# Fourier mixing layer: split-table preparation, normed-tile order and stage-two PSUM waits rearranged across PE, ACT and DVE

A Trainium2 kernel in raw Bass, reviewed for correctness before it was run.

## The reference

~~~python
import jax, jax.numpy as jnp
from jax import lax
import numpy as np
D_MODEL = 1024
BATCH = 1
SEQ = 128
DEPTH = 4
DEC_BATCH = 1
DEC_SEQ = 512
PAST_LEN = 128
GRID_W = 64
N_MIXERS = 3
N_HEADS = 16
N_KV_HEADS = 4
HEAD_DIM = D_MODEL // N_HEADS
Q_PER_KV = N_HEADS // N_KV_HEADS
QKV_DIM = (N_HEADS + 2 * N_KV_HEADS) * HEAD_DIM
WINDOW = 128
BLOCK = 128
ROPE_THETA = 10000.0
POOL_WINDOWS = (2, 4, 8, 16)
N_POOL_GROUPS = 4
POOL_GROUP_DIM = D_MODEL // N_POOL_GROUPS
N_FFT_GROUPS = 4
FFT_GROUP_DIM = D_MODEL // N_FFT_GROUPS
D_FF = ((8 * D_MODEL // 3 + 127) // 128) * 128
CONV_W = 3
EPS = 1e-6
NEG_INF = -1e30
N_ATTN_LAYERS = (DEPTH + 2) // 3
N_POOL_LAYERS = (DEPTH + 1) // 3
N_FFT_LAYERS = DEPTH // 3
kernel_name = 'hybrid_diffusion_prefix_trunk_step'
def rmsnorm(x, g):
    xf = x.astype(jnp.float32)
    y = xf * lax.rsqrt(jnp.mean(xf * xf, axis=-1, keepdims=True) + EPS)
    return (y * g.astype(jnp.float32)).astype(x.dtype)
def ada_mods(cond, w, b):
    cond = cond.reshape(-1, D_MODEL)
    mod = (jax.nn.silu(cond) @ w + b)[:, None, :]
    return jnp.split(mod, 6, axis=-1)
def modulate(h, shift, scale):
    return h * (1 + scale) + shift
def axial_rope(x):
    L = x.shape[1]
    rows_n = L // GRID_W
    rows = jnp.repeat(jnp.arange(rows_n), GRID_W)
    cols = jnp.tile(jnp.arange(GRID_W), rows_n)
    half = HEAD_DIM // 2
    inv_freq = 1.0 / (ROPE_THETA ** (jnp.arange(0, half, 2, dtype=jnp.float32) / half))
    def rot(xp, pos):
        ang = pos.astype(jnp.float32)[:, None] * inv_freq
        cos = jnp.cos(ang)[None, :, None, :]
        sin = jnp.sin(ang)[None, :, None, :]
        x1, x2 = jnp.split(xp.astype(jnp.float32), 2, axis=-1)
        return jnp.concatenate([x1 * cos - x2 * sin, x1 * sin + x2 * cos], axis=-1)
    return jnp.concatenate([rot(x[..., :half], rows), rot(x[..., half:], cols)], axis=-1).astype(x.dtype)
def qkv_proj(h, w_qkv, q_norm, k_norm):
    B, L, _ = h.shape
    q, k, v = jnp.split(h @ w_qkv, [N_HEADS * HEAD_DIM, (N_HEADS + N_KV_HEADS) * HEAD_DIM], axis=-1)
    q = rmsnorm(q.reshape(B, L, N_HEADS, HEAD_DIM), q_norm)
    k = rmsnorm(k.reshape(B, L, N_KV_HEADS, HEAD_DIM), k_norm)
    v = v.reshape(B, L, N_KV_HEADS, HEAD_DIM)
    return q, k, v
def attend_block(qb, keys, values, masks, sink):
    scale = HEAD_DIM ** -0.5
    scores = []
    for kp, mk in zip(keys, masks):
        s = jnp.einsum('bqkgd,bskd->bkgqs', qb, kp).astype(jnp.float32) * scale
        if mk is not None:
            s = jnp.where(mk, s, NEG_INF)
        scores.append(s)
    sink_f = sink.astype(jnp.float32).reshape(1, N_KV_HEADS, Q_PER_KV, 1)
    m = sink_f
    for s in scores:
        m = jnp.maximum(m, jnp.max(s, axis=-1))
    denom = jnp.exp(sink_f - m)
    out = jnp.zeros(qb.shape, jnp.float32)
    for s, vp in zip(scores, values):
        p = jnp.exp(s - m[..., None])
        denom = denom + jnp.sum(p, axis=-1)
        out = out + jnp.einsum('bkgqs,bskd->bqkgd', p.astype(vp.dtype), vp).astype(jnp.float32)
    out = out / jnp.moveaxis(denom, -1, 1)[..., None]
    return out.astype(qb.dtype)
def context_attention(q, k, v, sink):
    B, S = q.shape[:2]
    nqb = S // BLOCK
    qg = jnp.moveaxis(q.reshape(B, nqb, BLOCK, N_KV_HEADS, Q_PER_KV, HEAD_DIM), 1, 0)
    out = lax.map(lambda qb: attend_block(qb, [k], [v], [None], sink), qg)
    return jnp.moveaxis(out, 0, 1).reshape(B, S, N_HEADS * HEAD_DIM)
def latent_attention(q, k, v, ctx_k, ctx_v, sink):
    B, L = q.shape[:2]
    nqb = L // BLOCK
    qg = jnp.moveaxis(q.reshape(B, nqb, BLOCK, N_KV_HEADS, Q_PER_KV, HEAD_DIM), 1, 0)
    pad = ((0, 0), (BLOCK, BLOCK), (0, 0), (0, 0))
    k_pad = jnp.pad(k, pad)
    v_pad = jnp.pad(v, pad)
    qi = jnp.arange(BLOCK)
    sj = jnp.arange(3 * BLOCK)
    band = jnp.abs((sj[None, :] - BLOCK) - qi[:, None]) <= WINDOW
    def one_block(args):
        n, qb = args
        kw = lax.dynamic_slice_in_dim(k_pad, n * BLOCK, 3 * BLOCK, axis=1)
        vw = lax.dynamic_slice_in_dim(v_pad, n * BLOCK, 3 * BLOCK, axis=1)
        kpos = n * BLOCK - BLOCK + sj
        mask = band & ((kpos >= 0) & (kpos < L))[None, :]
        return attend_block(qb, [kw, ctx_k], [vw, ctx_v], [mask, None], sink)
    out = lax.map(one_block, (jnp.arange(nqb), qg))
    return jnp.moveaxis(out, 0, 1).reshape(B, L, N_HEADS * HEAD_DIM)
def pool_mix(h, w, scale):
    B, L, D = h.shape
    hf = h.astype(jnp.float32)
    cs = jnp.concatenate([jnp.zeros((B, 1, D), jnp.float32), jnp.cumsum(hf, axis=1)], axis=1)
    t = jnp.arange(L)
    outs = []
    for g, win in enumerate(POOL_WINDOWS):
        lo = win // 2
        hi = win - lo - 1
        start = jnp.clip(t - lo, 0, L)
        end = jnp.clip(t + hi + 1, 0, L)
        csg = cs[..., g * POOL_GROUP_DIM:(g + 1) * POOL_GROUP_DIM]
        mean = (csg[:, end] - csg[:, start]) / (end - start).astype(jnp.float32)[None, :, None]
        outs.append(mean - hf[..., g * POOL_GROUP_DIM:(g + 1) * POOL_GROUP_DIM])
    pooled = jnp.stack(outs, axis=2).astype(h.dtype)
    mixed = jnp.einsum('blgc,gcd->blgd', pooled, w).reshape(B, L, D)
    return mixed * scale
def fourier_mix(h, w):
    B, L, D = h.shape
    hg = h.astype(jnp.float32).reshape(B, L, N_FFT_GROUPS, FFT_GROUP_DIM)
    f = jnp.fft.fft2(hg, axes=(1, 3), norm='ortho').real
    return f.reshape(B, L, D).astype(h.dtype) @ w
def conv_ffn(h, w_in, conv_w, conv_b, w_out):
    u = h @ w_in
    up = jnp.pad(u, ((0, 0), (1, 1), (0, 0)))
    u = up[:, :-2] * conv_w[0] + up[:, 1:-1] * conv_w[1] + up[:, 2:] * conv_w[2] + conv_b
    gate, val = jnp.split(u, 2, axis=-1)
    return (jax.nn.silu(gate) * val) @ w_out
def trunk(x, cond, ctx_k_cache, ctx_v_cache, weights):
    (norm_mix, norm_ffn, ada_w, ada_b, attn_w_qkv, attn_q_norm, attn_k_norm, attn_sink, attn_w_o,
     pool_w, pool_scale, fnet_w, ffn_w_in, ffn_conv_w, ffn_conv_b, ffn_w_out) = weights
    is_latent = ctx_k_cache is not None
    ks, vs = [], []
    for i in range(DEPTH):
        kind, j = i % N_MIXERS, i // N_MIXERS
        sh1, sc1, g1, sh2, sc2, g2 = ada_mods(cond, ada_w[i], ada_b[i])
        h = modulate(rmsnorm(x, norm_mix[i]), sh1, sc1)
        if kind == 0:
            q, k, v = qkv_proj(h, attn_w_qkv[j], attn_q_norm[j], attn_k_norm[j])
            if is_latent:
                o = latent_attention(axial_rope(q), axial_rope(k), v,
                                     ctx_k_cache[:, j], ctx_v_cache[:, j], attn_sink[j])
            else:
                o = context_attention(q, k, v, attn_sink[j])
                ks.append(k)
                vs.append(v)
            mix = o @ attn_w_o[j]
        elif kind == 1:
            mix = pool_mix(h, pool_w[j], pool_scale[j])
        else:
            mix = fourier_mix(h, fnet_w[j])
        x = x + g1 * mix
        h = modulate(rmsnorm(x, norm_ffn[i]), sh2, sc2)
        x = x + g2 * conv_ffn(h, ffn_w_in[i], ffn_conv_w[i], ffn_conv_b[i], ffn_w_out[i])
    return x, ks, vs
def setup_inputs(seed: int = 0) -> dict:
    key = jax.random.key(seed)
    ks = jax.random.split(key, 24)
    def nrm(k, shape, scale=1.0):
        return jax.random.normal(k, shape, jnp.float32) * scale
    cache_shape = (DEC_BATCH, N_ATTN_LAYERS, PAST_LEN, N_KV_HEADS, HEAD_DIM)
    return {
        'x_prompt': nrm(ks[0], (BATCH, SEQ, D_MODEL)),
        'x_sample': nrm(ks[1], (DEC_BATCH, DEC_SEQ, D_MODEL)),
        'cache_k': nrm(ks[2], cache_shape),
        'cache_v': nrm(ks[3], cache_shape),
        'c': nrm(ks[4], (DEC_BATCH, D_MODEL)),
        'c_ctx': nrm(ks[5], (D_MODEL,)),
        'norm_mix': 1.0 + nrm(ks[6], (DEPTH, D_MODEL), 0.1),
        'norm_ffn': 1.0 + nrm(ks[7], (DEPTH, D_MODEL), 0.1),
        'ada_w': nrm(ks[8], (DEPTH, D_MODEL, 6 * D_MODEL), 0.5 * D_MODEL ** -0.5),
        'ada_b': nrm(ks[9], (DEPTH, 6 * D_MODEL), 0.02),
        'attn_w_qkv': nrm(ks[10], (N_ATTN_LAYERS, D_MODEL, QKV_DIM), D_MODEL ** -0.5),
        'attn_q_norm': 1.0 + nrm(ks[11], (N_ATTN_LAYERS, HEAD_DIM), 0.1),
        'attn_k_norm': 1.0 + nrm(ks[12], (N_ATTN_LAYERS, HEAD_DIM), 0.1),
        'attn_sink': nrm(ks[13], (N_ATTN_LAYERS, N_HEADS)),
        'attn_w_o': nrm(ks[14], (N_ATTN_LAYERS, N_HEADS * HEAD_DIM, D_MODEL), (N_HEADS * HEAD_DIM) ** -0.5),
        'pool_w': nrm(ks[15], (N_POOL_LAYERS, N_POOL_GROUPS, POOL_GROUP_DIM, POOL_GROUP_DIM), POOL_GROUP_DIM ** -0.5),
        'pool_scale': 1.0 + nrm(ks[16], (N_POOL_LAYERS, D_MODEL), 0.1),
        'fnet_w': nrm(ks[17], (N_FFT_LAYERS, D_MODEL, D_MODEL), D_MODEL ** -0.5),
        'ffn_w_in': nrm(ks[18], (DEPTH, D_MODEL, 2 * D_FF), D_MODEL ** -0.5),
        'ffn_conv_w': nrm(ks[19], (DEPTH, CONV_W, 2 * D_FF), CONV_W ** -0.5),
        'ffn_conv_b': nrm(ks[20], (DEPTH, 2 * D_FF), 0.02),
        'ffn_w_out': nrm(ks[21], (DEPTH, D_FF, D_MODEL), D_FF ** -0.5),
    }
def reference(x_prompt, x_sample, cache_k, cache_v, c, c_ctx, norm_mix, norm_ffn, ada_w, ada_b,
              attn_w_qkv, attn_q_norm, attn_k_norm, attn_sink, attn_w_o, pool_w, pool_scale, fnet_w,
              ffn_w_in, ffn_conv_w, ffn_conv_b, ffn_w_out):
    weights = (norm_mix, norm_ffn, ada_w, ada_b, attn_w_qkv, attn_q_norm, attn_k_norm, attn_sink,
               attn_w_o, pool_w, pool_scale, fnet_w, ffn_w_in, ffn_conv_w, ffn_conv_b, ffn_w_out)
    y_prompt, ctx_ks, ctx_vs = trunk(x_prompt, c_ctx, None, None, weights)
    new_cache_k = jnp.stack(ctx_ks, axis=1)
    new_cache_v = jnp.stack(ctx_vs, axis=1)
    y_sample, _, _ = trunk(x_sample, c, cache_k, cache_v, weights)
    return (y_prompt, y_sample, new_cache_k, new_cache_v)
_drawn_inputs = setup_inputs
def setup_inputs(seed=0):
    import zlib
    import numpy as np
    out = dict(_drawn_inputs(seed))
    spreads = {}
    factors = {'cache_k': 3.174, 'attn_q_norm': 8.0, 'attn_sink': 8.0, 'ffn_conv_b': 5.079}
    for name, (base, spread) in spreads.items():
        noise = np.random.default_rng([zlib.crc32(name.encode()), seed]).standard_normal(out[name].shape)
        drawn = base * np.exp(spread * noise) if base else spread * noise
        out[name] = __import__('jax').numpy.asarray(drawn.astype(out[name].dtype))
    for name, factor in factors.items():
        out[name] = (out[name] * factor).astype(out[name].dtype)
    return out
~~~

## The kernel before

This version passed the check below.

Parts that the change does not touch are left out, as marked.

~~~python
from contextlib import ExitStack
import numpy as np
import concourse.bass as bass
from concourse import mybir
F32 = mybir.dt.float32
F32R = mybir.dt.float32r
ALU = mybir.AluOpType
ACT = mybir.ActivationFunctionType
P = 128
D = 1024
KT = D // P
LAT, CTX = 512, 128
LAT0, CTX0 = 1, 514
NT = 642
TAIL = 256
MAIN = NT - TAIL
DEPTH = 4
KINDS = ("attn", "pool", "fnet", "attn")
HD = 64
NHEADS = 16
FCH = 258
FEVEN = FCH + CTX
ONE_BANKS = (7, 0, 1, 2, 3)
P_BANK, Q_BANK, E_BANK = 4, 5, 6
FF = 2816
FT = FF // P
HALF = FT // 2
AW = 256
NCH = 6 * D // AW
CT = AW // P
EPS = 1e-6
NEG = -1e30
WINDOWS = (2, 4, 8, 16)
REACH = 8
POOL_SPAN = [(max(P * b - REACH, 0), min(P * (b + 1) + REACH, LAT)) for b in range(LAT // P)]
POOL_AT = (0, P + REACH, P + REACH, 2 * P + 3 * REACH, 3 * P + 4 * REACH)
POOL_COLS = 4 * P + 4 * REACH
MIX_UNITS = {"attn": 20, "pool": 0, "fnet": 8}
FFN_UNITS = 2 * (2 * HALF + KT)
FIRST_CHUNKS = 2 * D // AW
FIRST_PAIRS = FIRST_CHUNKS // 2
FIRST_BATCHES = FIRST_PAIRS + 1
X_PARTS = ((0, 2), (2, 4), (4, 8))
FIRST_OUTPUT = {39: (0, 1, 2), 40: (3, 4), 41: (5,), 42: (6, 7)}
IDLE_TILES = {"pool": 17, "fnet": 23}
UP_ROWS = 10
DOWN_PAIRS = (8, 6)
HALF_TURNS = UP_ROWS + DOWN_PAIRS[0]
LAYER_TURNS = HALF_TURNS + UP_ROWS + DOWN_PAIRS[1]
SECOND_TILE = UP_ROWS + 2 * DOWN_PAIRS[0]
COND_COLS = 62
ROW_COLS = 32
SHIFT_AT = (0, CTX0 - 1)
SHIFTS = slice(0, CTX0, CTX0 - 1)
UNIT0 = [sum(MIX_UNITS[k] + FFN_UNITS for k in KINDS[:i]) for i in range(DEPTH + 1)]
SQ0 = [sum(2 * KT + (10 if k == "attn" else 0) for k in KINDS[:i]) for i in range(DEPTH)]
RMS0 = [sum(2 + (2 if k == "attn" else 0) for k in KINDS[:i]) for i in range(DEPTH)]
HFREE0 = [(KT - 1) * sum(k != "pool" for k in KINDS[:i]) for i in range(DEPTH)]
STREAMS = ((LAT0, LAT, 0), (CTX0, CTX, 1))
class Chain:
# ... lines 61 to 71 left out
def build(nc, t):
    with ExitStack() as ctx:
        def sb(name, shape, dt=F32, stack=None):
            return (stack or ctx).enter_context(nc.sbuf_tensor(name, shape, dt))
        def sem(name):
            return ctx.enter_context(nc.semaphore(name))
        x = sb("x", [P, KT, NT])
        h = sb("h", [P, KT, 2, NT], F32R)
        h_hi, h_lo = h[:, :, 0, :], h[:, :, 1, :]
        w_raw = [sb(f"w_raw{s}", [P, HALF, P]) for s in range(2)]
        w_hi = [sb(f"w_hi{s}", [P, HALF, P], F32R) for s in range(2)]
# ... lines 83 to 88 left out
        cond_act = sb("cond_act", [P, KT, COND_COLS])
        mods = [sb(f"mods{s}", [P, 48, 2]) for s in range(2)]
        ada_bias = sb("ada_bias", [P, DEPTH, 48, 2])
        gains = sb("gains", [P, DEPTH, 2, KT, 2])
# ... lines 93 to 172 left out
        ps = ctx.enter_context(nc.psum_tensor("ps", [P, 8, 512], F32))
        INV_LAT, INV_CTX = 4, 5
        SUMS = slice(256, 266)
        ADA_APART = ps[:, 6, 0:AW], ps[:, 7, 0:CT * ROW_COLS]
        ADA_SHARED = ps[:, 7, 0:AW], ps[:, 7, AW:AW + CT * ROW_COLS]
# ... lines 178 to 271 left out
        dve_own = sem("dve_own")
        def folds(rows, near, far):
            half = LAT // 2
            return ((rows[:, LAT0:LAT0 + half + 1], near[:, 0:half + 1]),
# ... lines 276 to 303 left out
        COND_CONSTS = ((cond_act, "cond"), (pick, "pick"), (ada_bias, "ada_bias"), (gains, "gains"))
        CONSTS = ((pool_scale, "pool_scale"),
                  (two_heads, "two_heads"), (ident, "ident"),
                  (head_gain, "head_gain"), (sink, "sink"))
        JOINED = ((LAT0, CTX0 - LAT0, 0), (CTX0, CTX, 1))
        N_SETUP = 7
        STAGE_IN = (5, 5, 5, 10)
        TOKEN_BLOCKS = [LAT0 + P * n for n in range(LAT // P)] + [CTX0]
        KEYS = ((128, 384), (0, 384), (0, 384), (128, 384), (128, 256))
        FIRST_KEYS = (0, 0, 1, 2, 4)
        CACHED = (384, 384, 384, 0)
        SPAN = ((128, 512), (0, 512), (0, 512), (0, 384), (128, 256))
        BLOCKS = ((1, 2, 3), (0, 1, 2, 3), (0, 1, 2, 3), (0, 1, 2), (1,))
        WORK = [(nb, tile) for nb in range(5) for tile in range(KT)]
# ... lines 318 to 338 left out
        def _(sp):
            def load_unit(u, par, k, src):
                if not isinstance(u, int) or u >= 2:
                    sp.wait_ge(lo_made, u - 1)
                sp.dma_start(w_raw[par][:, 0:k, :], src).then_inc(raw_in[par], 16)
            def load_units(u0, n):
                for u in range(u0, u0 + n):
                    k, arr, row = units[u]
                    load_unit(u, u % 2, k, arr[row].rearrange("p (k c) -> p k c", k=k))
            def load_chunk(c, par, src):
                if not isinstance(c, int) or c >= 2:
                    sp.wait_ge(ada_mm, c - 1)
                sp.dma_start(ada_w[par][:], src).then_inc(ada_in[par], 16)
            def load_up_row(k, layer, half):
                sp.wait_ge(row_used, turns_in(layer, half) + k + 1)
# ... lines 354 to 368 left out
            for dst, src in COND_CONSTS:
                sp.dma_start(dst[:], t[src]).then_inc(cond_in, 16)
            load_chunk(0, 0, chunk_rows(first_chunk(0)))
            load_units(0, 2)
# ... lines 373 to 378 left out
            for dst, src in CONSTS:
                sp.dma_start(dst[:], t[src]).then_inc(const_in, 16)
            for p in range(4, FIRST_CHUNKS):
                load_first(p)
# ... lines 383 to 386 left out
            for layer, kind in enumerate(KINDS):
# ... lines 388 to 392 left out
                if kind == "attn":
                    for dst, src in ((rope_cos[:], t["rope_cos"]), (rope_sin[:], t["rope_sin"]),
                                     (band[:], t["band"]), (ck[:], t["cache_k"][a]), (cv[:], t["cache_v"][a])):
                        sp.dma_start(dst, src).then_inc(stage_in, 16)
                elif kind == "fnet":
                    sp.dma_start(tab_raw[:, 0:2, :], t["dft"][8:10].rearrange("k p c -> p k c")).then_inc(tab_in[1], 16)
# ... lines 399 to 491 left out
        def _(pe):
            def products(par, kk, b, first, last, plain=False):
                main, wide = ps[:, 2 * par, 0:MAIN], ps[:, 2 * par + 1, :]
                wh, wl = w_hi[par][:, kk, :], w_lo[par][:, kk, :]
# ... lines 496 to 553 left out
            def first_tiles(kk):
                for s in range(2):
                    first_tile(s, kk)
            def block_sums(src, sel, cols, first=True, last=True):
                for tb in range(5):
                    at = TOKEN_BLOCKS[tb]
# ... lines 560 to 574 left out
            def sum_squares(layer, second):
# ... lines 576 to 587 left out
                pe.wait_ge(sq_added, (KT - 1) * (m + 1))
                block_sums(sq[(KT - 1) % 2], ones[:], 1, first=False).then_inc(sum_done, 1)
                keep_warm(3, ps[:, 7, 3 * P:4 * P])
            def sum_heads(layer, i):
# ... lines 592 to 672 left out
            for layer, kind in enumerate(KINDS):
# ... lines 674 to 678 left out
                if kind == "attn":
# ... lines 680 to 784 left out
                    for n in range(13, 20):
                        unit(u0 + n, n % 2, KT, h_tiles, None, (u0 + n) // 2, frees=(n == 19),
                             plain=(n == 19))
                elif kind == "pool":
                    def group_product(n):
                        par, g = n % 2, n // 2
# ... lines 791 to 821 left out
                else:
                    def stage_one(g):
                        pe.wait_ge(hl_made, low_base(layer, False) + 2 * g + 2)
                        for tb in range(5):
                            if g and tb < 4:
                                pe.wait_ge(ab_low, 4 * (g - 1) + tb + 1)
                            elif g:
                                pe.wait_ge(ab_high, 5 * g)
                            at = TOKEN_BLOCKS[tb]
                            for kk in range(2):
                                for n, (hx, tab) in enumerate(((h_hi, tab_hi), (h_hi, tab_lo), (h_lo, tab_hi))):
                                    mm = pe.matmul(ps[:, ONE_BANKS[tb], 0:FCH], hx[:, 2 * g + kk, at:at + P],
                                                   tab[:, kk, :], start=(kk == 0 and n == 0),
                                                   stop=(kk == 1 and n == 2))
                            mm.then_inc(one_done, 1)
                    def stage_two(g):
                        s = g % 2
                        pe.wait_ge(ab_low, 4 * g + 4)
                        pe.wait_ge(ab_high, 5 * g + 5)
                        if g:
                            pe.wait_ge(even_copied, g)
                            pe.wait_ge(folded_made, 2 * g)
                            pe.wait_ge(middle_put, 2 * g)
                        for bank, col, rows, first, part in ((P_BANK, 0, P, 2, 0), (Q_BANK, P, P, 6, P),
                                                             (E_BANK, 2 * P, 1, 2, 0)):
                            pe.matmul(ps[0:rows, bank, FCH:FEVEN], ab_ctx[s][:, col:col + rows],
                                      ctx_tab[:, part:part + P], start=True, stop=True)
                            for tb in range(4):
                                for n, (ab, tab) in enumerate(((ab_hi[s], tab_hi), (ab_hi[s], tab_lo),
                                                               (ab_lo[s], tab_hi))):
                                    mm = pe.matmul(ps[0:rows, bank, 0:FCH], ab[:, tb, col:col + rows],
                                                   tab[:, first + tb, :], start=(tb == 0 and n == 0),
                                                   stop=(tb == 3 and n == 2), skip_group_check=True)
                            mm.then_inc(two_done, 1)
                    pe.wait_ge(tabl_made, 2)
                    stage_one(0)
                    stage_one(1)
                    pe.wait_ge(tabl_made, 10)
                    pe.wait_ge(ctx_tab_in, 16)
                    stage_two(0)
                    stage_one(2)
                    stage_two(1)
                    stage_one(3)
                    stage_two(2)
                    stage_two(3)
                    def folded(kk):
                        pe.wait_ge(fold_low, kk + 1)
                    for n in range(KT):
                        unit(u0 + n, n % 2, KT, h_tiles, folded if n == 0 else None, (u0 + n) // 2,
                             frees=(n == KT - 1), plain=(n == KT - 1))
# ... lines 872 to 896 left out
        def _(act):
# ... lines 898 to 915 left out
            def square_free(layer, second, kk):
# ... lines 917 to 922 left out
                elif m:
                    act.wait_ge(sq_added, (KT - 1) * m)
                    if second and KINDS[layer] == "attn":
                        act.wait_ge(heads_summed, 4 * (layer // 3 + 1))
            def square(kk, src):
                dst = sq_sum if kk == 0 else sq[kk % 2]
                act.activation(dst[:], src, ACT.Square).then_inc(sq_made, 1)
            def square_tile(layer, second, kk):
                if layer == 0 and not second:
# ... lines 932 to 950 left out
            def query_rms(a, b):
# ... lines 952 to 954 left out
                act.activation(q_rms[:, 4 * b:4 * b + 4, 4, :],
                               ps[:, INV_CTX, 0:P].rearrange("p (j r) -> p j r", j=4)[:, :, 0:2],
                               ACT.Copy).then_inc(q_root, 1)
            def gained(layer, second, tiles):
                m = 2 * layer + second
                shift = 24 if second else 0
                for kk in tiles:
# ... lines 962 to 966 left out
                    if second and KINDS[layer] != "pool":
                        if kk < KT - 1:
                            act.wait_ge(h_free, HFREE0[layer] + kk + 1)
                        else:
                            act.wait_ge(unit_done, UNIT0[layer] + MIX_UNITS[KINDS[layer]])
                    if m:
                        act.activation(h_hi[:, kk, SHIFTS], mods[layer % 2][:, shift + kk, :], ACT.Copy)
# ... lines 974 to 976 left out
                    op.then_inc(hh_made, 1)
            def norm(layer, second, first=0):
                m = 2 * layer + second
                if not explicit(layer, second):
                    gained(layer, second, range(first, KT))
                if m:
                    root(rms_base(layer, second), sum_done, m + 1, 1.0 / D, 1)
            def shifted(layer, tiles):
                md = mods[layer % 2]
                for kk in tiles:
# ... lines 987 to 991 left out
                    op.then_inc(hh_made, 1)
            def high_tables(rows):
                for n in rows:
                    act.wait_ge(tab_in[0 if n < 8 else 1], 16)
# ... lines 996 to 1015 left out
            act.wait_ge(ada_done, FIRST_BATCHES)
            act.activation(first_shift[:, :, 0, :], mods[0][:, 0:KT, :], ACT.Copy).then_inc(shift_high, 1)
            act.wait_ge(unit_done, 2)
            act.wait_ge(shift_low, 1)
# ... lines 1020 to 1023 left out
            for layer, kind in enumerate(KINDS):
                u0 = UNIT0[layer]
                norm(layer, False, KT if layer == 0 else 0 if explicit(layer, False) else KT - 1)
                if kind == "attn":
# ... lines 1028 to 1048 left out
                    for n in range(12):
# ... lines 1050 to 1070 left out
                        if 6 <= n < V0:
                            act.wait_ge(heads_summed, 4 * a + 3)
                        elif n < Q0 and layer:
                            act.wait_ge(sq_added, (KT - 1) * (2 * layer + 1))
                        for at, nn, cnd in JOINED:
                            src, bias = scaled[n % 2][:, at:at + nn], scaled[n % 2][:, SHIFT_AT[cnd]:SHIFT_AT[cnd] + 1]
                            if n < Q0:
                                op = act.activation(sq[n % 2][:, at:at + nn], src, ACT.Square, bias=bias)
                            elif n < V0:
                                m, to = (CTX, LAT) if cnd else (LAT, 0)
                                op = act.activation(q_sq[:, (n - Q0) % 4, to:to + m], scaled[n % 2][:, at:at + m],
                                                    ACT.Square, bias=bias)
                            if n < V0 and cnd:
                                op.then_inc(sq_made, 1)
                            op = act.activation(qkv[:, n, at:at + nn], src, ACT.Identity, bias=bias)
                        op.then_inc(qkv_out, 1)
                    def out_hi(w):
                        nb, tile = WORK[w - w0]
                        act.wait_ge(o_done, w + 1)
                        act.activation(h_hi[:, tile, TOKEN_BLOCKS[nb]:TOKEN_BLOCKS[nb] + P],
                                       out_bank(layer, w), ACT.Copy).then_inc(oh_made, 1)
                    for w in range(w0 + 2, w0 + 43):
# ... lines 1093 to 1100 left out
                if kind == "pool":
                    shifted(layer, range(4))
                    for g in range(4):
                        for n in (2 * g, 2 * g + 1):
                            act.wait_ge(z_done, n + 1)
                            if g:
                                act.wait_ge(pool_done, n - 1)
                            act.activation(z[n % 2][:], z_product(n % 2), ACT.Copy).then_inc(z_made, 1)
                        if g < 2:
                            shifted(layer, (2 * g + 4, 2 * g + 5))
                        for n in (2 * g, 2 * g + 1):
                            square_tile(layer, True, n)
                        if g:
                            gained(layer, True, (2 * g - 2, 2 * g - 1))
                    norm(layer, True, KT - 2)
                if kind == "fnet":
                    high_tables(range(4))
                    shifted(layer, range(4))
                    high_tables(range(4, 10))
                    def ab_highs(g):
                        if g >= 2:
                            act.wait_ge(two_done, 3 * (g - 1))
                        for tb in range(5):
                            act.wait_ge(one_done, 5 * g + tb + 1)
                            act.activation(ab_hi[g % 2][:, tb, :] if tb < 4 else ab_ctx[g % 2][:],
                                           ps[:, ONE_BANKS[tb], 0:FCH], ACT.Copy).then_inc(ab_high, 1)
                    def folded_high(g):
                        act.wait_ge(two_done, 3 * g + 1)
                        if g:
                            act.wait_ge(folded_made, 2 * g)
                        act.activation(even_sb[:], ps[:, P_BANK, 0:FEVEN], ACT.Copy).then_inc(even_copied, 1)
                        act.wait_ge(folded_made, 2 * g + 2)
                        fold_parts(2 * g, diff, total).then_inc(fold_high, 1)
                        act.wait_ge(two_done, 3 * g + 3)
                        act.wait_ge(fold_low, 2 * g + 1)
                        for dst in (diff, total):
                            act.activation(dst[0:1, :], ps[0:1, E_BANK, 0:FEVEN], ACT.Copy).then_inc(middle_put, 1)
                        act.wait_ge(middle_put, 2 * g + 2)
                        fold_parts(2 * g + 1, total, diff).then_inc(fold_high, 1)
                    def fold_parts(kk, near, far):
                        for dst, src in folds(h_hi[:, kk, :], near, far):
                            op = act.activation(dst, src, ACT.Copy)
                        return op
                    ab_highs(0)
                    ab_highs(1)
                    shifted(layer, (4, 5))
                    folded_high(0)
                    ab_highs(2)
                    shifted(layer, (6, 7))
                    folded_high(1)
                    ab_highs(3)
                    folded_high(2)
                    folded_high(3)
                if kind != "pool":
                    ul = u0 + MIX_UNITS[kind] - KT
                    for n in range(KT - 2):
                        split_next(ul + n)
                        square_tile(layer, True, n)
                    tail_copy(ul + KT - 2, 0)
                    gained(layer, True, (0,))
                    split_hi(ul + KT, 0, KT, (ul + KT) // 2)
                    square_tile(layer, True, KT - 2)
                    gained(layer, True, range(1, KT - 2))
                    no_tail(ul + KT - 1)
                    square_tile(layer, True, KT - 1)
# ... lines 1166 to 1193 left out
                for half in range(2):
# ... lines 1195 to 1197 left out
                    def gate_high(p, i=0):
                        act.wait_ge(prod_made, i * 2 + (p0 + p + 2))
                        if p >= KT:
                            dst = f_hi[:, p, :]
                        else:
                            dst = f_hi[:, bass.ds(i * 2 + p, 1), :].rearrange("p a n -> p (a n)")
                        act.activation(dst, prod[:], ACT.Copy).then_inc(fh_made, 1)
                    padded(ub, 0, ub // 2, v0 // 2, v0, KT)
                    with act.Fori(0, HALF // 2 - 1) as i:
# ... lines 1207 to 1241 left out
        def _(dve):
            own = Chain(dve, dve_own)
            def split_lo(u, par, k):
                dve.wait_ge(hi_made, u + 1)
                dve.tensor_tensor(w_lo[par][:, 0:k, :], w_raw[par][:, 0:k, :], w_hi[par][:, 0:k, :].bitcast(F32),
                                  ALU.subtract).then_inc(lo_made, 1)
            def split_next(u):
                if u + 2 < len(units):
# ... lines 1250 to 1262 left out
            def up_dots(k, layer, half):
# ... lines 1264 to 1272 left out
                else:
                    dst, bias = (a.rearrange("p a c -> p (a c)") for a in (
                        mods[(layer + 1) % 2][:, bass.ds(tile, 1), :], ada_bias[:, layer + 1, bass.ds(tile, 1), :]))
                dve.tensor_tensor(dst, dots[:, 0, :], bias, ALU.add).then_inc(row_put, 1)
            def down_pair(j, par, turn, layer, half):
                r = j + (turns_in(layer, half) + UP_ROWS)
# ... lines 1279 to 1307 left out
            def gain(layer, second):
# ... lines 1309 to 1313 left out
                sc = 32 if second else 8
                dve.scalar_tensor_tensor(gain_now[:], md[:, sc:sc + KT, :], 1.0,
                                         gains[:, layer, int(second), :, :], ALU.add, ALU.mult).then_inc(gain_made, 1)
                dve.wait_ge(gain_made, m + FIRST_PAIRS)
                if KINDS[layer] == "pool" and not second:
                    own.link(dve.tensor_tensor(pool_gate[:], md[:, 16:16 + KT, :], pool_scale[:], ALU.mult))
            def first_mods(j):
                dve.wait_ge(ada_col, j + 1)
                cols = ADA_APART[1].rearrange("p (n b c) -> p b n c", n=CT, c=2)[:, 0, :, :]
                now = slice(CT * j, CT * j + CT)
                tiles = slice(KT + CT * j, KT + CT * j + CT)
                dve.tensor_tensor(mods[0][:, tiles, :], cols, ada_bias[:, 0, tiles, :], ALU.add).then_inc(ada_done, 1)
                dve.wait_ge(ada_done, j + 1)
                dve.scalar_tensor_tensor(gain_now[:, now, :], mods[0][:, KT + CT * j:KT + CT * j + CT, :], 1.0,
                                         gains[:, 0, 0, now, :], ALU.add, ALU.mult).then_inc(gain_made, 1)
                dve.wait_ge(gain_made, j + 1)
            def gained_low(layer, second, tiles):
                m = 2 * layer + second
                shift = 24 if second else 0
                for kk in tiles:
                    dve.wait_ge(hh_made, KT * m + kk + 1)
                    if m:
                        dve.tensor_tensor(h_lo[:, kk, SHIFTS], mods[layer % 2][:, shift + kk, :],
                                          h_hi[:, kk, SHIFTS].bitcast(F32), ALU.subtract)
                    for at, n, cnd in STREAMS:
                        op = dve.scalar_tensor_tensor(h_lo[:, kk, at:at + n], x[:, kk, at:at + n],
                                                      gain_now[:, kk, cnd:cnd + 1],
                                                      h_hi[:, kk, at:at + n].bitcast(F32),
                                                      ALU.mult, ALU.subtract)
                    op.then_inc(hl_made, 1)
            def split_tables(rows):
                for n in rows:
                    dve.wait_ge(tabh_made, n + 1)
                    dve.tensor_tensor(tab_lo[:, n, :], tab_raw[:, (n + 2) % 10, :], tab_hi[:, n, :].bitcast(F32),
                                      ALU.subtract).then_inc(tabl_made, 1)
            def add_square(layer, second, kk=KT - 1):
                dve.wait_ge(sq_made, sq_base(layer, second) + kk + 1)
# ... lines 1351 to 1353 left out
            def norm(layer, second, first=0):
                m = 2 * layer + second
                r = rms_base(layer, second)
                if KINDS[layer] == "pool" and second:
                    add_square(layer, True)
                if first == 0:
                    gain(layer, second)
                if not explicit(layer, second):
                    gained_low(layer, second, range(first, KT))
                if m:
                    invert(r, 1)
                if KINDS[layer] == "fnet" and not second:
                    split_tables(range(4))
                dve.wait_ge(inv_turned, r + 1)
                dve.tensor_copy(rstd[:, LAT0:LAT0 + LAT], ps[:, INV_LAT, :])
                dve.tensor_copy(rstd[:, CTX0:CTX0 + CTX], ps[:, INV_CTX, 0:CTX]).then_inc(rstd_made, 1)
                dve.wait_ge(rstd_made, m + 1)
            def mixed(ul, layer, gate):
                for n in range(KT - 1):
                    if n == KT - 2:
                        gain(layer, True)
                    update(ul + n, n % 2, n, gate)
                    if n == KT - 2:
                        gained_low(layer, True, (0,))
                    split_next(ul + n)
                gained_low(layer, True, range(1, 4))
                update(ul + KT - 1, 1, KT - 1, gate, True)
                gained_low(layer, True, (4, 5))
                add_square(layer, True)
                gained_low(layer, True, (6, 7))
                split_next(ul + KT - 1)
            def normed_tiles(layer, tiles):
                base, md = KT * 2 * layer, mods[layer % 2]
                for kk in tiles:
                    if kk >= 2:
                        if KINDS[layer] == "pool":
                            dve.wait_ge(hh_made, base + kk - 1)
                        else:
                            dve.wait_ge(hl_made, low_base(layer, False) + kk - 1)
                    for at, n, cnd in STREAMS:
                        op = dve.scalar_tensor_tensor(xn[kk % 2][:, at:at + n], x[:, kk, at:at + n],
                                                      gain_now[:, kk, cnd:cnd + 1], rstd[:, at:at + n],
                                                      ALU.mult, ALU.mult)
                    op.then_inc(xn_made, 1)
                if KINDS[layer] == "pool":
                    return
                for kk in tiles:
                    dve.wait_ge(hh_made, base + kk + 1)
                    dve.wait_ge(xn_made, KT * (layer - 1) + kk + 1)
                    for at, n, cnd in STREAMS:
                        op = dve.scalar_tensor_tensor(h_lo[:, kk, at:at + n], xn[kk % 2][:, at:at + n],
                                                      md[:, kk, cnd:cnd + 1],
                                                      h_hi[:, kk, at:at + n].bitcast(F32), ALU.add, ALU.subtract)
                    op.then_inc(hl_made, 1)
            def add_tails(u, par):
                dve.wait_ge(tail_copied, u + 1)
                dve.tensor_tensor(tail[par][:], ps[:, 2 * par + 1, 0:TAIL], tail[par][:],
                                  ALU.add).then_inc(tail_added, 1)
# ... lines 1412 to 1424 left out
            def update(u, par, o, gate, plain=False):
                dve.wait_ge(unit_done, u + 1)
                end = ps[:, 2 * par + 1, 0:TAIL] if plain else tail[par][:]
                for at, n, src, cnd in ((LAT0, MAIN - LAT0, ps[:, 2 * par, LAT0:MAIN], 0),
                                        (MAIN, LAT0 + LAT - MAIN, end[:, 0:LAT0 + LAT - MAIN], 0),
                                        (CTX0, CTX, end[:, CTX0 - MAIN:NT - MAIN], 1)):
# ... lines 1431 to 1437 left out
                    else:
                        xt = x[:, bass.ds(o, 1), at:at + n].rearrange("p a n -> p (a n)")
                        gt = gate[:, bass.ds(o, 1), cnd]
                    op = dve.scalar_tensor_tensor(xt, src, gt, xt, ALU.mult, ALU.add)
                op.then_inc(taken[par], 1)
            dve.wait_ge(cond_in, 16 * len(COND_CONSTS))
# ... lines 1444 to 1474 left out
            dve.wait_ge(shift_high, 1)
            dve.tensor_tensor(first_shift[:, :, 1, :], mods[0][:, 0:KT, :], first_shift[:, :, 0, :].bitcast(F32),
                              ALU.subtract).then_inc(shift_low, 1)
            norm(0, False, KT)
            rescale(0, 0)
            dve.wait_ge(const_in, 16 * len(CONSTS))
            own.link(dve.tensor_scalar(neg_sink[:], sink[:], -1.0, None, ALU.mult))
            for layer, kind in enumerate(KINDS):
                u0 = UNIT0[layer]
                if layer:
                    norm(layer, False, 0 if explicit(layer, False) else KT - 1)
                if kind in ("pool", "fnet"):
                    normed_tiles(layer, (0, 1))
                    normed_tiles(layer, (2, 3))
                if kind == "fnet":
                    split_tables(range(4, 10))
                gate = pool_gate if kind == "pool" else mods[layer % 2][:, 16:16 + KT, :]
                if kind == "attn":
                    a = layer // 3
                    r0 = RMS0[layer] + 1
                    dve.wait_ge(stage_in, 16 * STAGE_IN[layer])
                    def rotate(i):
                        n = K0 + i
                        dve.wait_ge(inv_turned, r0 + i + 1)
                        dve.wait_ge(qkv_out, 12 * a + n + 1)
                        lat = qkv[:, n, LAT0:LAT0 + LAT]
                        for tokens, inv in ((lat, ps[:, INV_LAT, :]),
                                            (qkv[:, n, CTX0:CTX0 + CTX], ps[:, INV_CTX, 0:CTX])):
# ... lines 1503 to 1563 left out
                    def out_lo(w):
# ... lines 1565 to 1567 left out
                        dve.tensor_tensor(h_lo[:, tile, cols], out_bank(layer, w),
                                          h_hi[:, tile, cols].bitcast(F32), ALU.subtract).then_inc(ol_made, 1)
                    def value_copies(v):
                        dve.wait_ge(v_turned, 2 * a + v + 1)
# ... lines 1572 to 1617 left out
                        dve.wait_ge(ada_done, FIRST_BATCHES + 1)
                    mixed(u0 + 12, layer, gate)
                else:
                    if kind == "fnet":
                        def ab_lows(g):
                            if g >= 2:
                                dve.wait_ge(two_done, 3 * (g - 1))
                            for tb in range(4):
                                dve.wait_ge(ab_high, 5 * g + tb + 1)
                                dve.tensor_tensor(ab_lo[g % 2][:, tb, :], ps[:, ONE_BANKS[tb], 0:FCH],
                                                  ab_hi[g % 2][:, tb, :].bitcast(F32),
                                                  ALU.subtract).then_inc(ab_low, 1)
                        def folded_low(g):
                            dve.wait_ge(even_copied, g + 1)
                            dve.wait_ge(two_done, 3 * g + 2)
                            if g:
                                dve.wait_ge(fold_low, 2 * g)
                            dve.tensor_tensor(diff[:], even_sb[:], ps[:, Q_BANK, 0:FEVEN],
                                              ALU.subtract).then_inc(folded_made, 1)
                            dve.tensor_tensor(total[:], even_sb[:], ps[:, Q_BANK, 0:FEVEN],
                                              ALU.add).then_inc(folded_made, 1)
                            for c, (near, far) in enumerate(((diff, total), (total, diff))):
                                dve.wait_ge(fold_high, 2 * g + c + 1)
                                for (dst, src), (high, _) in zip(folds(h_lo[:, 2 * g + c, :], near, far),
                                                                 folds(h_hi[:, 2 * g + c, :], near, far)):
                                    op = dve.tensor_tensor(dst, src, high.bitcast(F32), ALU.subtract)
                                op.then_inc(fold_low, 1)
                        ab_lows(0)
                        ab_lows(1)
                        normed_tiles(layer, (4, 5))
                        folded_low(0)
                        ab_lows(2)
                        normed_tiles(layer, (6, 7))
                        folded_low(1)
                        ab_lows(3)
                        folded_low(2)
                        folded_low(3)
                        mixed(u0, layer, gate)
                    else:
                        for g in range(4):
                            if g < 2:
                                normed_tiles(layer, (2 * g + 4, 2 * g + 5))
                            if g == 1:
                                dve.wait_ge(xn_made, KT * layer)
                                gain(layer, True)
                            if g >= 2:
                                gained_low(layer, True, (2 * g - 4, 2 * g - 3))
                            for n in (2 * g, 2 * g + 1):
                                dve.wait_ge(pool_done, n + 1)
# ... lines 1667 to 1672 left out
                norm(layer, True, KT - 2 if kind == "pool" else KT)
                gate = mods[layer % 2][:, 40:40 + KT, :]
                last = layer + 1 == DEPTH
                if kind == "attn":
# ... lines 1677 to 1690 left out
                def gate_low(p, pair, made):
# ... lines 1692 to 1694 left out
                    else:
                        fh, fl = (ff[:, bass.ds(p, 1), :].rearrange("p a n -> p (a n)") for ff in (f_hi, f_lo))
                    dve.tensor_tensor(fl, prod[:], fh.bitcast(F32), ALU.subtract).then_inc(fl_made, 1)
                for half in range(2):
                    ub = u0 + MIX_UNITS[kind] + half * (2 * HALF + KT)
# ... lines 1700 to 1804 left out
def lay_out(i):
# ... lines 1806 to 1832 left out
    q_gain = np.tile(i["attn_q_norm"], (1, 2))
    head_gain = np.stack([q_gain, np.tile(i["attn_k_norm"], (1, 2)), q_gain[:, partner]], -1)
# ... lines 1835 to 1859 left out
def kernel(**inputs):
# ... lines 1861 to 1866 left out
    t = {k[3:]: nc.dram_tensor(k, v.shape, F32, kind="ExternalInput").ap() for k, v in arrays.items()}
    for name, shape in (("y", (P, KT, NT)), ("new_k", (2, P, 2, CTX)), ("new_v", (2, P, 2, CTX))):
        t[name] = nc.dram_tensor(f"out_{name}", shape, F32, kind="ExternalOutput").ap()
# ... lines 1870 to 1876 left out
~~~

## The change

The change shortens the Fourier layer's critical path. Stage one needs only table rows 0 and 1, so DVE makes those two low parts in the norm and the other eight in the gaps after `ab_lows(0)` and `ab_lows(1)`, while ACT makes all ten high parts at once. PE's single waits before stage two become one wait per PSUM bank, so each bank in turn (P, Q, E) waits for its own table rows (g = 0) or for its own previous contents to have been read (g ≥ 1). The last two normed tiles and the two halves of the first fold are interleaved on ACT and DVE, and the PE warm-up count drops from 23 to 21.

~~~diff
--- before.py
+++ after.py
@@ -41,9 +41,9 @@
 FIRST_PAIRS = FIRST_CHUNKS // 2
 FIRST_BATCHES = FIRST_PAIRS + 1
 X_PARTS = ((0, 2), (2, 4), (4, 8))
 FIRST_OUTPUT = {39: (0, 1, 2), 40: (3, 4), 41: (5,), 42: (6, 7)}
-IDLE_TILES = {"pool": 17, "fnet": 23}
+IDLE_TILES = {"pool": 17, "fnet": 21}
 UP_ROWS = 10
 DOWN_PAIRS = (8, 6)
 HALF_TURNS = UP_ROWS + DOWN_PAIRS[0]
 LAYER_TURNS = HALF_TURNS + UP_ROWS + DOWN_PAIRS[1]
@@ -837,14 +837,18 @@
                     def stage_two(g):
                         s = g % 2
                         pe.wait_ge(ab_low, 4 * g + 4)
                         pe.wait_ge(ab_high, 5 * g + 5)
-                        if g:
-                            pe.wait_ge(even_copied, g)
-                            pe.wait_ge(folded_made, 2 * g)
-                            pe.wait_ge(middle_put, 2 * g)
                         for bank, col, rows, first, part in ((P_BANK, 0, P, 2, 0), (Q_BANK, P, P, 6, P),
                                                              (E_BANK, 2 * P, 1, 2, 0)):
+                            if g and bank == P_BANK:
+                                pe.wait_ge(even_copied, g)
+                            elif g and bank == Q_BANK:
+                                pe.wait_ge(folded_made, 2 * g)
+                            elif g:
+                                pe.wait_ge(middle_put, 2 * g)
+                            if g == 0:
+                                pe.wait_ge(tabl_made, first + 4)
                             pe.matmul(ps[0:rows, bank, FCH:FEVEN], ab_ctx[s][:, col:col + rows],
                                       ctx_tab[:, part:part + P], start=True, stop=True)
                             for tb in range(4):
                                 for n, (ab, tab) in enumerate(((ab_hi[s], tab_hi), (ab_hi[s], tab_lo),
@@ -855,9 +859,8 @@
                             mm.then_inc(two_done, 1)
                     pe.wait_ge(tabl_made, 2)
                     stage_one(0)
                     stage_one(1)
-                    pe.wait_ge(tabl_made, 10)
                     pe.wait_ge(ctx_tab_in, 16)
                     stage_two(0)
                     stage_one(2)
                     stage_two(1)
@@ -1113,25 +1116,25 @@
                         if g:
                             gained(layer, True, (2 * g - 2, 2 * g - 1))
                     norm(layer, True, KT - 2)
                 if kind == "fnet":
-                    high_tables(range(4))
+                    high_tables(range(10))
                     shifted(layer, range(4))
-                    high_tables(range(4, 10))
                     def ab_highs(g):
                         if g >= 2:
                             act.wait_ge(two_done, 3 * (g - 1))
                         for tb in range(5):
                             act.wait_ge(one_done, 5 * g + tb + 1)
                             act.activation(ab_hi[g % 2][:, tb, :] if tb < 4 else ab_ctx[g % 2][:],
                                            ps[:, ONE_BANKS[tb], 0:FCH], ACT.Copy).then_inc(ab_high, 1)
-                    def folded_high(g):
+                    def lower_high(g):
                         act.wait_ge(two_done, 3 * g + 1)
                         if g:
                             act.wait_ge(folded_made, 2 * g)
                         act.activation(even_sb[:], ps[:, P_BANK, 0:FEVEN], ACT.Copy).then_inc(even_copied, 1)
                         act.wait_ge(folded_made, 2 * g + 2)
                         fold_parts(2 * g, diff, total).then_inc(fold_high, 1)
+                    def upper_high(g):
                         act.wait_ge(two_done, 3 * g + 3)
                         act.wait_ge(fold_low, 2 * g + 1)
                         for dst in (diff, total):
                             act.activation(dst[0:1, :], ps[0:1, E_BANK, 0:FEVEN], ACT.Copy).then_inc(middle_put, 1)
@@ -1143,15 +1146,19 @@
                         return op
                     ab_highs(0)
                     ab_highs(1)
                     shifted(layer, (4, 5))
-                    folded_high(0)
+                    lower_high(0)
+                    shifted(layer, (6,))
+                    upper_high(0)
+                    shifted(layer, (7,))
                     ab_highs(2)
-                    shifted(layer, (6, 7))
-                    folded_high(1)
+                    lower_high(1)
+                    upper_high(1)
                     ab_highs(3)
-                    folded_high(2)
-                    folded_high(3)
+                    for g in (2, 3):
+                        lower_high(g)
+                        upper_high(g)
                 if kind != "pool":
                     ul = u0 + MIX_UNITS[kind] - KT
                     for n in range(KT - 2):
                         split_next(ul + n)
@@ -1362,9 +1369,9 @@
                     gained_low(layer, second, range(first, KT))
                 if m:
                     invert(r, 1)
                 if KINDS[layer] == "fnet" and not second:
-                    split_tables(range(4))
+                    split_tables(range(2))
                 dve.wait_ge(inv_turned, r + 1)
                 dve.tensor_copy(rstd[:, LAT0:LAT0 + LAT], ps[:, INV_LAT, :])
                 dve.tensor_copy(rstd[:, CTX0:CTX0 + CTX], ps[:, INV_CTX, 0:CTX]).then_inc(rstd_made, 1)
                 dve.wait_ge(rstd_made, m + 1)
@@ -1382,9 +1389,13 @@
                 add_square(layer, True)
                 gained_low(layer, True, (6, 7))
                 split_next(ul + KT - 1)
             def normed_tiles(layer, tiles):
-                base, md = KT * 2 * layer, mods[layer % 2]
+                normed_whole(layer, tiles)
+                if KINDS[layer] == "fnet":
+                    normed_low(layer, tiles)
+            def normed_whole(layer, tiles):
+                base = KT * 2 * layer
                 for kk in tiles:
                     if kk >= 2:
                         if KINDS[layer] == "pool":
                             dve.wait_ge(hh_made, base + kk - 1)
@@ -1394,10 +1405,10 @@
                         op = dve.scalar_tensor_tensor(xn[kk % 2][:, at:at + n], x[:, kk, at:at + n],
                                                       gain_now[:, kk, cnd:cnd + 1], rstd[:, at:at + n],
                                                       ALU.mult, ALU.mult)
                     op.then_inc(xn_made, 1)
-                if KINDS[layer] == "pool":
-                    return
+            def normed_low(layer, tiles):
+                base, md = KT * 2 * layer, mods[layer % 2]
                 for kk in tiles:
                     dve.wait_ge(hh_made, base + kk + 1)
                     dve.wait_ge(xn_made, KT * (layer - 1) + kk + 1)
                     for at, n, cnd in STREAMS:
@@ -1485,10 +1496,8 @@
                     norm(layer, False, 0 if explicit(layer, False) else KT - 1)
                 if kind in ("pool", "fnet"):
                     normed_tiles(layer, (0, 1))
                     normed_tiles(layer, (2, 3))
-                if kind == "fnet":
-                    split_tables(range(4, 10))
                 gate = pool_gate if kind == "pool" else mods[layer % 2][:, 16:16 + KT, :]
                 if kind == "attn":
                     a = layer // 3
                     r0 = RMS0[layer] + 1
@@ -1626,33 +1635,45 @@
                                 dve.wait_ge(ab_high, 5 * g + tb + 1)
                                 dve.tensor_tensor(ab_lo[g % 2][:, tb, :], ps[:, ONE_BANKS[tb], 0:FCH],
                                                   ab_hi[g % 2][:, tb, :].bitcast(F32),
                                                   ALU.subtract).then_inc(ab_low, 1)
-                        def folded_low(g):
+                        def even_and_odd(g):
                             dve.wait_ge(even_copied, g + 1)
                             dve.wait_ge(two_done, 3 * g + 2)
                             if g:
                                 dve.wait_ge(fold_low, 2 * g)
                             dve.tensor_tensor(diff[:], even_sb[:], ps[:, Q_BANK, 0:FEVEN],
                                               ALU.subtract).then_inc(folded_made, 1)
                             dve.tensor_tensor(total[:], even_sb[:], ps[:, Q_BANK, 0:FEVEN],
                                               ALU.add).then_inc(folded_made, 1)
-                            for c, (near, far) in enumerate(((diff, total), (total, diff))):
-                                dve.wait_ge(fold_high, 2 * g + c + 1)
-                                for (dst, src), (high, _) in zip(folds(h_lo[:, 2 * g + c, :], near, far),
-                                                                 folds(h_hi[:, 2 * g + c, :], near, far)):
-                                    op = dve.tensor_tensor(dst, src, high.bitcast(F32), ALU.subtract)
-                                op.then_inc(fold_low, 1)
+                        def folded_low(kk, near, far):
+                            dve.wait_ge(fold_high, kk + 1)
+                            for (dst, src), (high, _) in zip(folds(h_lo[:, kk, :], near, far),
+                                                             folds(h_hi[:, kk, :], near, far)):
+                                op = dve.tensor_tensor(dst, src, high.bitcast(F32), ALU.subtract)
+                            op.then_inc(fold_low, 1)
+                        def both_low(g):
+                            even_and_odd(g)
+                            folded_low(2 * g, diff, total)
+                            folded_low(2 * g + 1, total, diff)
                         ab_lows(0)
+                        split_tables(range(2, 6))
                         ab_lows(1)
-                        normed_tiles(layer, (4, 5))
-                        folded_low(0)
+                        split_tables(range(6, 10))
+                        normed_whole(layer, (4, 5))
+                        normed_low(layer, (4, 5))
+                        even_and_odd(0)
+                        normed_whole(layer, (6,))
+                        folded_low(0, diff, total)
+                        normed_whole(layer, (7,))
+                        normed_low(layer, (6,))
+                        folded_low(1, total, diff)
+                        normed_low(layer, (7,))
                         ab_lows(2)
-                        normed_tiles(layer, (6, 7))
-                        folded_low(1)
+                        both_low(1)
                         ab_lows(3)
-                        folded_low(2)
-                        folded_low(3)
+                        both_low(2)
+                        both_low(3)
                         mixed(u0, layer, gate)
                     else:
                         for g in range(4):
                             if g < 2:
~~~

## The check

The check is the build for the chip, then a run in the instruction-level simulator with its race detector on. The run must end, and the outputs must be finite and agree with the reference within bounds. The ways it can end:

A. it passes
B. a data race: two accesses to the same memory (SBUF, PSUM or DRAM) that nothing orders, a PSUM bank conflict among them
C. a semaphore race: a wait that different increments can meet, or an increment or clear that is not ordered with a wait and can change what the wait sees
D. deadlock or hang: instructions wait on each other for ever, whether the build finds the cycle, the simulator stops, or the run times out
E. NaN or inf turns up in an output or on the way
F. wrong values: finite, but they differ from the reference by more than the check allows
G. a read of memory that was never written or still holds another tile's data, or an access out of bounds
H. the build refuses the kernel: no space, an operand or instruction that the hardware rules do not allow, or a check of the builder such as low-precision accumulation
I. the chip stops the program with an error

## The review, before the run

**Low tables against stage two.** `tab_lo` is now finished later, so PE's thresholds matter most. `split_tables` runs over 0–1, then 2–5, then 6–9, so `tabl_made` rises in row order. Stage one reads rows 0 and 1 after `pe.wait_ge(tabl_made, 2)`. In `stage_two(0)`, `first + 4` gives 6 for P (rows 2–5), 10 for Q (rows 6–9) and 6 for E (rows 2–5). Each value covers the rows read. DVE waits for `tabh_made` before each low row, so the high rows are covered too.

**Deadlock over the tables.** The split of 2–5 follows `ab_lows(0)`, which needs `stage_one(0)`. The split of 6–9 follows `ab_lows(1)`, which needs `stage_one(1)`. PE issues both stage ones before it asks for 6 or 10, so there is no cycle.

**PSUM reuse for g ≥ 1.**
- Bank 4 is read only by ACT's `even_sb` copy, and `even_copied >= g` orders that.
- Bank 5 is read only by DVE's two folds, and `folded_made >= 2g` orders those.
- Bank 6 is read only by ACT's two middle copies, and `middle_put >= 2g` orders those.

Dropping the joint wait therefore loses nothing. Banks 4 and 5 also hold the `INV_LAT` and `INV_CTX` rows. DVE copies those to `rstd` before any `ab_low`, and PE waits for `ab_low >= 4`.

**`ab` buffers.** `ab_highs(g)` and `ab_lows(g)` still wait for `two_done >= 3(g-1)`, and PE still waits for `ab_low >= 4g+4` and `ab_high >= 5g+5`.

**`xn` slots.** Tile 6 reuses `xn[0]` after `hl_made >= low_base+5`, and tile 7 reuses `xn[1]` after `low_base+6`. `normed_low(4,5)` supplies both and has itself waited for ACT's `hh_made`, so both readers are finished. Whole and low parts each run 4, 5, 6, 7, so the counts keep their meaning.

**Interleaving for g = 0.**
- ACT runs `shifted(4,5)`, `lower_high(0)`, `shifted(6)`, `upper_high(0)`, `shifted(7)`.
- DVE runs whole and low 4,5, `even_and_odd(0)`, whole 6, fold 0, whole 7, low 6, fold 1, low 7.
- `lower_high(0)` waits for `folded_made >= 2`, which `even_and_odd(0)` gives once `even_copied` is 1.
- `shifted(6)` needs whole 6, which comes straight after.
- Fold 0 needs `fold_high` 1, already issued by ACT. `upper_high(0)` needs `fold_low` 1 from that fold.
- Low 6 needs `shifted(6)`, fold 1 needs `fold_high` 2, and low 7 needs `shifted(7)`.

Every wait points to work already issued. `stage_one(2)` needs `low_base+6` and `stage_one(3)` needs `low_base+8`. Both arrive without needing those stages.

**`diff` and `total`.** The middle-row writes still wait for `fold_low >= 2g+1`. Fold 1 reads them after `fold_high`, which follows `middle_put`. The next `even_and_odd(g)` waits for `fold_low >= 2g`.

**Folding in place.** `h_hi` and `h_lo` tiles 2g and 2g+1 are overwritten only after `two_done >= 3g+1`, and PE has run `stage_one(g)` by then.

**Pool path.** `normed_tiles` now calls `normed_whole` and stops for pool, which matches the old early return. `normed_low` computes its own `base` and `md`.

**Numerics.** The arithmetic and operands are unchanged. The new warm-up count should only alter idle matmuls.

**Least trusted.** `high_tables(range(10))` now makes ACT wait for `tab_in[1]` before `shifted(range(4))`. That DMA is issued at the start of the layer, and the SP waits just before it are not shown. A gate on this layer's `hh_made` or `hl_made` would close a cycle, but a gate on the previous layer would not, and the latter is far likelier.

The second doubt is memory shared with `tab_raw`, now read until after `ab_lows(1)`. ACT's `even_sb` write follows `shifted(4,5)`, hence `normed_whole(4,5)`, hence all the splits. An `ab_lo`, `ab_hi` or `ab_ctx` overlapping `tab_raw` would break, and nothing shown suggests that.

Chances: A 86%, B 4%, C 1%, D 4%, E 1%, F 2%, G 1%, H 1%, I 0%.

Forecast: A.

## The result

The version passed the check. It also gave the right result on a Trainium2 chip.

## Which parts matter

Each of these was run through the same check:

- the change without its part at lines 45 to 847 (from `IDLE_TILES = {"pool": 17, "fnet": 23}`) of the kernel before: failed with a data race ("RaceCondition: Single-core race (core 0) / READ(tab_lo) without proper synchronization with prior op WRITE(tab_lo) which is DVE instruction #1955, but this READ is only synchronized with DVE instructions through #1954. / Prior Instruction I-19660 : DVE TensorTensor wait:S[tabh_made]>=3 out=[dt.float32r@tab_lo_set+516:[[2580, 128], [1, 258]]] in=[dt.float32@tab_raw_set+1032:[[2580, 128], [1, 258]], dt.float32@tab_hi_set+516:[[2580, 128], [1, 258]]] op=AluOpType.subtract  update:S[tabl_made]++1")
- the change without its part at lines 859 to 1119 (from `pe.wait_ge(tabl_made, 10)`) of the kernel before: passed the check
- the change without its part at lines 1489 to 1654 (from `if kind == "fnet":`) of the kernel before: read memory that it had not written, or went out of bounds ("RuntimeError: Attempt to read data for sbuf tensor tab_lo (id: 92) accessed memory that's potentially conflicting with /   - f (line 75, ")

## Why

**PE's thresholds cover the table rows it reads.** `split_tables` now runs over rows 0–1, 2–5 and 6–9, so `tabl_made` rises in row order. `pe.wait_ge(tabl_made, first + 4)` asks for 6 before P (rows 2–5), 10 before Q (rows 6–9) and 6 before E (rows 2–5). The run without the first part shows that this wait is essential. There the old wait for 10 was already gone and the new one absent.

The race named in that run is on row 2: the offset 516 is 2 × `FCH` (258), and the write waits for `tabh_made>=3`, which is `n + 1` for n = 2. The read was ordered only through DVE #1954, one before the write at #1955. That fits `pe.wait_ge(ab_low, 4 * g + 4)`, whose last `ab_lows(0)` write comes just before `split_tables(range(2, 6))`. Writing `first + 3` instead would leave P's row 5 uncovered (not run).

**A count tells how many rows exist, not which ones.** The run without the third part shows this. The norm then made rows 0–1 and the old `split_tables(range(4, 10))` made rows 4–9, so rows 2 and 3 were never made. P's wait for 6 could pass after rows 4–7, and `stage_two(0)` would then read rows 2 and 3. The failure was an illegal read of `tab_lo`, though its text is cut off. Only eight increments existed in that variant, so Q's wait for 10 could never have passed. That later hang was not reached.

**The tables close no cycle.** PE runs `stage_one(0)` and `stage_one(1)` before any wait for 6 or 10. DVE makes rows 2–5 after `ab_lows(0)` and rows 6–9 after `ab_lows(1)`. The run without the second part put the wait for 10 back after both stage ones and the old ACT table order back, and it passed. That part is therefore not needed for correctness. Placing the wait for 10 before `stage_one(1)` would close a cycle, since rows 6–9 follow `ab_lows(1)` (not run).

**Each PSUM bank waits for its own readers.** ACT alone copies P to `even_sb` and raises `even_copied`. DVE alone reads Q, twice, and raises `folded_made` by 2 per group. ACT alone reads E, twice, and raises `middle_put` by 2 per group. PE waits for `g`, `2 * g` and `2 * g` at the matching bank. Leaving out the `middle_put` wait would let PE overwrite E while ACT still reads it (not run).

**The interleaved first fold makes progress.** ACT runs `lower_high(0)`, `shifted(layer, (6,))`, `upper_high(0)`, `shifted(layer, (7,))`. DVE runs `even_and_odd(0)`, whole 6, fold 0, whole 7, low 6, fold 1, low 7. ACT meets tile 6 after `lower_high(0)`, and DVE makes whole 6 before fold 0, so neither waits for something behind itself. Moving whole 6, whole 7 and low 6 after fold 1 would leave fold 1 waiting for `upper_high(0)`, which stands behind `shifted` of tile 6 (not run; the waits inside `shifted` are left out of the listing).

**`xn` is reused safely.** Tile 6 waits for low 4 and tile 7 for low 5. Each low part had itself waited for ACT's `hh_made`.

**Not settled.** No run took out the split of `folded_high`, the new `normed_whole` and `normed_low`, or the norm's shorter split on its own. The effect of `IDLE_TILES` at 21 was not tested on its own. No timing is shown.

## On a chip

A simulator pass alone leaves open what real engine timing does when PE fills one of the stage-two banks while ACT or DVE still reads another. The Trainium skill's PSUM page reports overlapping accesses by two engines to different banks as clean and overlapping accesses to the same bank and quadrant as an error. The chip's result was right, though that shows one outcome and not every timing.

## The review in hindsight

The forecast was right. The deciding step was the row count: the review wrote that `first + 4` "gives 6 for P (rows 2–5), 10 for Q (rows 6–9) and 6 for E (rows 2–5)" and concluded "Each value covers the rows read". The run without that part raced on row 2 of `tab_lo`, so this was the place that mattered.

The review also checked that the splits come in row order. The run without the new DVE order, which lost rows 2 and 3, shows that this was needed.

The place it trusted least was ACT's earlier wait for `tab_in[1]`. The passing version shows that it closes no cycle, and the run with the old order of `high_tables` passed as well, so the choice there was free. No run contradicted a step of the argument. The remark that the warm-up count "should only alter idle matmuls" was an assumption, as its use is not in the listing. The pass bears out that it does no harm.

## What to carry to other kernels

When one wait for all of a table is replaced by several smaller waits, write down for each consumer which rows it reads, and check that the producer makes them in exactly the order the counter implies. A counter reaching 6 says only that six rows exist: with rows 2 and 3 skipped, the failing run read memory it should not have. Treat the removal of the old wait and the addition of the new ones as one change, since the run with the removal but without the addition raced at the first uncovered row.
